# A change to a kernel

A Trainium2 kernel in raw Bass. Each change is traced through the code before it is run; then its result is given, and at the end why.

## The inputs

From the reference program:

~~~python
D_MODEL = 1024
BATCH = 1
SEQ = 512
DEPTH = 2
GRID_W = 64
CTX_LEN = 256
N_MIXERS = 2
N_ATTN_LAYERS = (DEPTH + N_MIXERS - 1) // N_MIXERS
N_RET_LAYERS = DEPTH // N_MIXERS
HEAD_DIM = 64
N_HEADS = D_MODEL // HEAD_DIM
N_KV_HEADS = N_HEADS // 4
GQA_GROUP = N_HEADS // N_KV_HEADS
WINDOW = 128
ATTN_BLOCK = 128
ATTN_PROJ = (N_HEADS + 2 * N_KV_HEADS) * HEAD_DIM
RET_HEADS = D_MODEL // 256
RET_QK_DIM = D_MODEL // RET_HEADS
RET_V_DIM = 2 * D_MODEL // RET_HEADS
RET_VWIDTH = 2 * D_MODEL
RET_CHUNK = 128
RET_PROJ = 2 * D_MODEL + 2 * RET_VWIDTH
D_FF = -(-8 * D_MODEL // (3 * 256)) * 256
ROPE_BASE = 10000.0
EPS = 1e-6
NEG_INF = -1e30
HY_WIDTH = D_MODEL // 4
HY_GROUPS = 4
ATT_WIDTH = D_MODEL // 2
ATT_HEADS = 4
ATT_HEAD_DIM = ATT_WIDTH // (2 * ATT_HEADS)
POOL_WINDOWS = (2, 4, 8, 16)
POOL_WIDTH = D_MODEL - HY_WIDTH - ATT_WIDTH
POOL_GROUP = POOL_WIDTH // len(POOL_WINDOWS)
IN_WIDTH = 3 * HY_WIDTH + 3 * ATT_WIDTH + POOL_WIDTH
ROPE_THETA = 500000.0
def setup_inputs(seed=0):
    out = dict(first_inputs(seed))
    for name, value in second_inputs(seed + 1).items():
        if name != "x":
            out[name + "_2"] = value
    return out
def setup_inputs(seed=0):
    import zlib
    import numpy as np
    out = dict(_drawn_inputs(seed))
    spreads = {}
    factors = {'norm1_g': 4.291,
     'norm2_g': 4.164,
     'attn_q_norm': 8.0,
     'attn_k_norm': 8.0,
     'attn_sink': 8.0,
     'ret_gn_g': 6.874,
     'hy_conv_b_2': 3.981,
     'hy_fb1_2': 5.807,
     'hy_freq1_2': 5.002,
     'hy_fb2_2': 4.341,
     'hy_freq2_2': 5.056,
     'att_lq1_2': 8.0,
     'att_lk1_2': 4.78,
     'att_lk2_2': 9.41,
     'att_subln_g_2': 3.531,
     'pool_b_2': 7.455,
     'pool_scale_2': 3.926,
     'moe_bgc_2': 5.582,
     'moe_bgf_2': 28.236,
     'ple_bg_2': 27.55,
     'att_lq2_2': 3.278}
    for name, (base, spread) in spreads.items():
        noise = np.random.default_rng([zlib.crc32(name.encode()), seed]).standard_normal(out[name].shape)
        drawn = base * np.exp(spread * noise) if base else spread * noise
        out[name] = jnp.asarray(drawn.astype(out[name].dtype))
    for name, factor in factors.items():
        out[name] = (out[name] * factor).astype(out[name].dtype)
    return out
~~~

## The kernel

This version passes the check below. Parts that the changes do not touch are left out, as marked.

~~~python
import itertools
import math
from contextlib import ExitStack
import numpy as np
import concourse.bass as bass
from concourse import mybir
from concourse.alu_op_type import AluOpType as ALU
F32 = mybir.dt.float32
F32R = mybir.dt.float32r
ACT = mybir.ActivationFunctionType
AX = mybir.AxisListType
P = 128
D = 1024
S = 512
# ... lines 15 to 20 left out
ROWS = 32
NUNIT = (2 * S + 16 * (ROWS - 1)) // ROWS
NQ = -(-NUNIT // 4)
EW = 6144
PLACES = (14336, 31400, 39680, 6144, 24576)
# ... lines 26 to 29 left out
PI = 3.1415925
NX = 6144
NB = 13056
NR = 18432
SW16 = [(i + 16) % 32 for i in range(32)]
SW8 = [(q + 8) % 16 if q < 16 else q for q in range(32)]
PCOLS = {}
_at = 0
def _col(name, n):
    global _at
    PCOLS[name] = (_at, n)
    _at += n
for _n, _w in (("cc", 16), ("ada_b", 96), ("n1", 16), ("n2", 16), ("qn", 1), ("kn", 1), ("sink", 16), ("dl", 8),
               ("gn", 16), ("ln0g", 8), ("ln0b", 8), ("ln1g", 16), ("ln1b", 16), ("ln2g", 16), ("ln2b", 16),
               ("cw", 36), ("cb", 12), ("hb", 4), ("fr1", 2), ("fb1", 2), ("fr2", 2), ("fb2", 2), ("sub", 2),
               ("pb", 4), ("psc", 4), ("pleb", 16), ("mb", 40)):
    _col(_n, _w)
NPRM = _at
def _plan():
    plan = [("att", 20), ("ff0", 66), ("ret", 64), ("ff1", 66)]
    for i in range(2):
        plan += [(f"win{i}", 14), (f"wqa{i}", 4), (f"wqk{i}", 0, 1), ("dft", 0, 1), (f"wqk{i}", 1, 2), ("dft", 1, 4),
                 ("idft", 4), (f"wout{i}", 8), (f"ple{i}", 10)]
    return [(name, i) for name, *n in plan for i in range(*n)]
UNITS = _plan()
def _steps():
    order = [(0, u) for u in range(4)]
    for n in range(NQ):
        if n + 1 < NQ:
            order += [(n + 1, u) for u in range(4)]
        order += [(n, 4), (n, 5)]
    return order
STEPS = _steps()
class Nothing:
    def then_inc(self, sem, by):
        return self
NOTHING = Nothing()
class Engine:
    def __init__(self, e):
        self.e, self.met, self.at = e, {}, ()
    def wait_ge(self, sem, value):
        if self.met.get(sem.name, 0) < value:
            self.met[sem.name] = value
            if self.e is not None:
                self.e.wait_ge(sem, value)
    def matmul(self, o, w, x, first, last):
        return NOTHING if self.e is None else self.e.matmul(o, w, x, start=first, stop=last)
    def transpose(self, o, x, ident):
        return NOTHING if self.e is None else self.e.transpose(o, x, ident)
    def activation(self, *a, **k):
        return NOTHING if self.e is None else self.e.activation(*a, **k)
    def tensor_copy(self, *a):
        return NOTHING if self.e is None else self.e.tensor_copy(*a)
    def tensor_tensor(self, *a):
        return NOTHING if self.e is None else self.e.tensor_tensor(*a)
    def tensor_scalar(self, *a):
        return NOTHING if self.e is None else self.e.tensor_scalar(*a)
    def scalar_tensor_tensor(self, *a):
        return NOTHING if self.e is None else self.e.scalar_tensor_tensor(*a)
    def tensor_tensor_reduce(self, *a):
        return NOTHING if self.e is None else self.e.tensor_tensor_reduce(*a)
    def reciprocal(self, o, x):
        return NOTHING if self.e is None else self.e.reciprocal(o, x)
    def reduce_max(self, o, x):
        return NOTHING if self.e is None else self.e.reduce_max(o, x, AX.X)
    def reduce_sum(self, o, x):
        return NOTHING if self.e is None else self.e.reduce_sum(o, x, AX.X)
    def memset(self, o, v):
        return NOTHING if self.e is None else self.e.memset(o, v)
    def stream_shuffle(self, o, x, mask):
        return NOTHING if self.e is None else self.e.stream_shuffle(o, x, mask)
    def dma_start(self, o, i):
        return NOTHING if self.e is None else self.e.dma_start(o, i)
    def dma_if(self, used, o, i):
        return NOTHING if self.e is None else self.e.dma_start(o, i, cond=used)
    def indirect_dma_start(self, *a):
        return NOTHING if self.e is None else self.e.indirect_dma_start(*a)
    def registers(self, name, x, n, high):
        if self.e is None:
            return [0] * n
# ... lines 110 to 118 stand in the diff
    def __init__(self, sem):
        self.sem, self.n, self.table, self.sure = sem, 0, {}, False
    def restart(self):
        self.n, self.sure = 0, True
    def done(self, *events, by=1):
        self.n += by
        for event in events:
            self.table[event] = self.n
        return self.sem, by
    def mark(self, event):
        self.table[event] = self.n
    def at(self, event):
        return self.sem, self.value(event)
    def value(self, event):
        return self.table[event] if self.sure else self.table.get(event, 0)
    def now(self):
        return self.sem, self.n
class Ring:
    def __init__(self, aps):
        self.aps, self.n, self.place, self.back, self.before = aps, 0, {}, {}, ()
    def restart(self):
        self.n = 0
    def take(self, name):
        self.place[name] = self.n
        self.n += 1
        return self.of(name)
    def of(self, name):
        return self.aps[self.place.get(name, 0) % len(self.aps)]
    def empty(self, name):
        n = self.place[name] - len(self.aps)
        return self.back.get(n, ()) if n >= 0 else self.before
    def give(self, name, *counts):
        self.back[self.place.get(name, -1)] = counts
    def behind(self, name, q):
        return self.back.get(self.place[name] + 1 + q - len(self.aps), ())
def build(nc, io, out):
    ctx = ExitStack()
    with ctx:
        def sb(name, shape, dt=F32):
            return ctx.enter_context(nc.sbuf_tensor(name, shape, dt))
        signals, rings = [], []
        def signal(name):
            signals.append(Signal(ctx.enter_context(nc.semaphore(name))))
            return signals[-1]
        def ring(aps):
            rings.append(Ring(aps))
            return rings[-1]
        XF = sb("XF", [P, NX])
        rt_at = nc.sbuf_base
        xf_at = rt_at - 4 * NX
        RT = sb("RT", [P, NR], F32R)
        RTX = nc.alloc_sbuf_tensor_at("RTX", [P, NR], F32, offset=rt_at)
        RTF = RT[:, :].bitcast(F32)
        bf_at = nc.sbuf_base
        BF = sb("BF", [P, NB])
        BFR = nc.alloc_sbuf_tensor_at("BFR", [P, NB], F32R, offset=bf_at)
        RAW = sb("RAW", [P, 2, UB * P])
        WH = sb("WH", [P, 3, UB * P], F32R)
        WL = sb("WL", [P, 3, UB * P], F32R)
        ALL = nc.alloc_sbuf_tensor_at("ALL", [P, (nc.sbuf_base - xf_at) // 4], F32, offset=xf_at)
        PRM = sb("PRM", [P, NPRM])
        IDT = sb("IDT", [P, P])
        MEAN = {n: sb(f"MEAN{n}", [P, P]) for n in (128, 512, 1024)}
        BD64 = sb("BD64", [P, P])
        SM = sb("SM", [P, 1100])
        SCR = sb("SCR", [P, 9, 512])
        IDR = sb("IDR", [P, P], F32R)
        TBL = sb("TBL", [P, 64])
        PLACE = sb("PLACE", [P, 8], mybir.dt.uint32)
        EXT = sb("EXT", [P, 4], mybir.dt.int32)
        WG = sb("WG", [P, 2, 160], F32R)
        HD = nc.dram_tensor("placed_in", (NQ * P, D), F32, kind="Internal").ap()
        OD = nc.dram_tensor("placed_out", (NQ * P, D), F32, kind="Internal").ap()
        ED = nc.dram_tensor("units", (4 * NQ, 4), mybir.dt.int32, kind="Internal").ap()
        EA = nc.dram_tensor("unit_places", (4 * NQ, 1), mybir.dt.int32, kind="Internal").ap()
        PS = ctx.enter_context(nc.psum_tensor("PS", [P, 8, 512], F32))
        PSF = PS[:, :, :].rearrange("p a b -> p (a b)")
        XS = [XF[:, 0:4096].rearrange("p (k t) -> p k t", k=8), XF[:, 4096:6144].rearrange("p (k t) -> p k t", k=8)]
        class Pair:
            def __init__(self, at, tiles, n):
# ... lines 199 to 202 left out
            def pair(self, k, c=0, n=None):
                n = self.hi.shape[2] if n is None else n
# ... lines 205 to 208 left out
        pe_done, act_done, dve_done, pool_done = (signal("s_" + n) for n in ("pe", "act", "dve", "pool"))
        prm_in, x_in, zero_out, placed, result_out = (signal(n) for n in ("l_prm", "l_x", "l_zero", "l_sc", "l_out"))
# ... lines 211 to 214 left out
        unit_in = [[signal(f"l_q{n}{z}") for z in range(2)] for n in range(NQ)]
        in_free, out_free, table_in = (signal(n) for n in ("s_in", "s_out", "l_tab"))
# ... lines 217 to 229 left out
        class Weights:
            def __init__(self):
# ... lines 232 to 239 left out
                for u, (name, i) in enumerate(UNITS):
# ... lines 241 to 256 left out
                    if p is not None:
# ... lines 258 to 269 left out
            def left_at(self, u):
                p, b = self.part_before[u], self.raw_before[u]
                return max(0 if p is None else pe_done.value(("unit", p)),
                           pe_done.value(("unit", b)) if b is not None and self.plain[b] else 0,
                           pe_done.value(("eo", 0, NQ - 1, 1)) if UNITS[u][0] == "win1" else 0)
# ... lines 275 to 277 left out
        def load_unit(sp, u):
            name, i = UNITS[u]
            r, b = W.raw[u], W.raw_before[u]
            if b is not None:
                sp.wait_ge(*(pe_done.at(("unit", b)) if W.plain[b] else W.lo_done(b)))
            if (name, i) in (("win1", 0), ("win1", 1)):
                sp.wait_ge(*pe_done.at(("eo", 0, NQ - 1, 1)))
            sp.dma_start(W.raw_aps[r], io[name][i]).then_inc(*W.raw_in[r].done(("raw", u), by=16))
        def hi_upto(act, event, last=len(UNITS)):
            while W.high < len(UNITS):
                u = W.high
                if u > last or W.left_at(u) > pe_done.value(event):
# ... lines 290 to 294 left out
                if W.part_before[u] is not None:
                    act.wait_ge(*pe_done.at(("unit", W.part_before[u])))
                act.wait_ge(*W.raw_in[W.raw[u]].at(("raw", u)))
                act.activation(hi, W.raw_aps[W.raw[u]], ACT.Copy).then_inc(*act_done.done(("hi", u)))
        def lo_upto(pool, event, last=len(UNITS)):
            while W.next_low < len(UNITS):
# ... lines 301 to 304 left out
                if u > last or W.left_at(u) > pe_done.value(event):
# ... lines 306 to 319 left out
        def next_block(pe):
            if W.b == UB:
                W.unit, W.b = next_unit(pe), 0
            w = [x[:, W.b * P:(W.b + 1) * P] for x in W.unit]
            W.b += 1
            return w
        def left():
            return [("unit", W.u)] if W.b == UB else []
        def act_constants(act, name, place, at, event):
            src = io[name]
            act.dma_start(BF[:, at:at + src.shape[1]], src).then_inc(*const_in[place].done(event, by=16))
# ... lines 331 to 335 left out
        def pe_project(pe, key, kt, parts, x, ready=None):
            outs = [take_bank(pe, key + (j,), n) for j, _, n in parts]
            for k in range(kt):
                w = next_block(pe)
                for j, _, n in parts:
                    if ready is not None:
# ... lines 342 to 347 left out
                for i, (o, (hi, lo)) in enumerate(zip(outs, xs)):
# ... lines 349 to 353 left out
        def pe_project_pair(pe, keys, parts, ready):
# ... lines 355 to 357 left out
            for i, k in itertools.product(range(len(parts)), range(8)):
                j = parts[i][0]
                for z, key in enumerate(keys):
                    if i == k == 0:
                        us.append((next_unit(pe), W.u))
                    unit, u = us[z]
# ... lines 364 to 366 left out
                    events = [key + (j,), *([("unit", u)] if i == len(parts) - 1 else [])] if k == 7 else []
                    three(pe, outs[z][i], [x[:, k * P:(k + 1) * P] for x in unit], h_pair(k, j), k == 0, k == 7, events)
        def pe_outputs(pe, key, kt, parts, x, ready, order=None):
            order = order or range(kt)
            outs = [[take_bank(pe, key + (m, j), n) for j, _, n in parts] for m in range(2)]
            for k, m in itertools.product(range(kt), range(2)):
# ... lines 373 to 380 left out
                for i, (o, (hi, lo)) in enumerate(zip(outs[m], xs)):
# ... lines 382 to 479 left out
        def free_h(eng, s):
            eng.wait_ge(*pe_done.at(("h used", s)))
# ... lines 482 to 510 left out
        def dve_residual(dve, s, m, parts, gate, before):
            for j, _, n in parts:
                dve.wait_ge(*pe_done.at((s, "out", m, j)))
                if before is not None:
# ... lines 515 to 528 left out
        def ada_row(b):
            row = (BF[:, 12288:12800], SCR[:, 8, :], RTX[:, 11264:11776])[b // 2]
            return row[:, 256 * (b % 2):256 * (b % 2) + 256]
# ... lines 532 to 543 left out
        def sp_ada(sp, a, b):
            for m in range(a, b):
                if m >= 40:
                    sp.wait_ge(*pe_done.at(("ada", m - 8)))
                elif m >= 32:
                    sp.wait_ge(*pe_done.at(("q", 7, 1)))
                elif m >= 19:
                    sp.wait_ge(*pe_done.at(("ada", m - 3)))
                elif m >= 12:
                    sp.wait_ge(*pe_done.at(("ada", m - 12)))
                sp.dma_start(ada_slot(m), io["ada0"][m]).then_inc(*ada_in[m % 12].done(("ada", m), by=16))
        def sp_ada1(sp, m):
            sp.wait_ge(*(dve_done.at(("ada1", m - 6)) if m >= 6 else dve_done.at("attention over")))
            sp.dma_start(RING1[m % 6], io["ada1"][m]).then_inc(*ada_in[m % 6].done(("ada1", m), by=16))
# ... lines 558 to 563 left out
        def pe_ada(pe):
# ... lines 565 to 575 left out
            pe_done.mark(("h used", "start"))
# ... lines 577 to 585 left out
        def act_start(act):
            act.dma_start(PRM[:, :], io["prm"]).then_inc(*prm_in.done(by=16))
            act.dma_start(IDT[:, :], io["ident"]).then_inc(*prm_in.done("all", by=16))
            act.dma_start(XF[:, :], io["xt"]).then_inc(*x_in.done("x", by=16))
# ... lines 590 to 722 left out
        def pe_head(pe, key, outs=None):
            if outs is None:
                outs = [take_bank(pe, key + (j,), n) for j, _, n in XP]
            pe_project_to(pe, outs, key, 8, XP, h_pair, h_ready("att"))
        def pe_project_to(pe, outs, key, kt, parts, x, ready, ks=None):
            for k in ks or range(kt):
# ... lines 729 to 736 left out
                for i, (o, (j, _, n)) in enumerate(zip(outs, parts)):
# ... lines 738 to 767 left out
        def act_head(act, key):
            i = HEADS.index(key)
            for j, _, n in XP:
                hi_upto(act, key + (j,))
                act.wait_ge(*pe_done.at(key + (j,)))
                if hn_before(i) is not None:
# ... lines 774 to 860 left out
        LAST = {blk: max(t for t, (b, jt) in enumerate(TILES) if b == blk) for blk in range(6)}
        def place_of(hh):
            return hh // 2 + 2 * (hh % 2)
        def pe_max(pe, g, it):
# ... lines 865 to 879 left out
            if nl:
                t = pe.matmul(PSF[:, o + 512:o + 512 + nl], w, k[:, lo * P:hi * P], True, False)
                edges = [kt for kt in range(lo, hi) if masked(blk, kt) is not None]
# ... lines 883 to 886 left out
        def pe_scores(pe, g, t):
# ... lines 888 to 898 left out
            if masked(blk, kt) is not None:
# ... lines 900 to 917 left out
        def pe_att(pe):
# ... lines 919 to 930 left out
            pe_done.mark(("unit", W.u - 1))
            pe_done.mark(("unit", W.u))
# ... lines 933 to 966 left out
            pe_done.mark(("h used", "att"))
# ... lines 968 to 999 left out
        def pe_att_out(pe, g, m):
# ... lines 1001 to 1023 left out
            if m == 7:
                pe_done.mark(("o used", g))
# ... lines 1026 to 1110 left out
        def act_fold(act, g, blk):
            o, c = OP[g][0 if blk < 4 else 1], blk * P - (0 if blk < 4 else S)
            act.wait_ge(*dve_done.at(("sv", g, blk)))
            if g:
                act.wait_ge(*pe_done.at(("o used", g - 1) if g < 3 else "heads"))
# ... lines 1116 to 1272 left out
        def pe_ff(pe, s, i, parts, following):
            rms_pe(pe, s, parts)
            for c, nf in enumerate(CHUNKS):
# ... lines 1276 to 1281 left out
                if c == len(CHUNKS) - 1:
                    pe_done.mark(("h used", s))
                pe_outputs(pe, (s, "out", c), nf, parts, lambda f, j: A_PAIR[j].pair(f),
                           lambda f, j: [pool_done.at((s, "act", c, f, j))])
                pe_done.mark((s, "a used", c))
        def act_ff(act, s, i, parts, before, following, square):
            rms_act(act, s, parts, AB[i][1][1], before)
            act_table(act, ACT.Silu)
            for c, nf in enumerate(CHUNKS):
                for f in range(nf):
# ... lines 1292 to 1305 left out
                    for j, _, n in parts:
                        act.wait_ge(*dve_done.at((s, "act", c, f, j)))
                        if c:
                            act.wait_ge(*pe_done.at((s, "a used", c - 1)))
# ... lines 1310 to 1319 left out
        def act_zero_rows(act, n):
            if n == 0:
                act.wait_ge(*dve_done.at("zero"))
            if n < NQ:
                for z in range(2):
                    act.dma_start(HD[n * P:n * P + P, 512 * z:512 * z + 512], ZERO).then_inc(*zero_out.done("all", by=16))
        def dve_ff(dve, s, i, parts, before, before_x, following, square):
            rms_dve(dve, s, parts, AB[i][1][0], AB[i][1][1], before)
            for c, nf in enumerate(CHUNKS):
# ... lines 1329 to 1361 left out
        def pool_ff(pool, s, i, parts, before):
            rms_pool(pool, s, parts, before)
            for c, nf in enumerate(CHUNKS):
# ... lines 1365 to 1394 left out
        def pe_ret(pe):
            rms_pe(pe, "ret", XP)
            for h in range(4):
# ... lines 1398 to 1403 left out
                for half in range(2):
# ... lines 1405 to 1407 left out
                    pe_done.mark(("unit", W.u - 1))
                    pe_done.mark(("unit", W.u))
# ... lines 1410 to 1430 left out
                if h == 3:
                    pe_done.mark(("h used", "ret"))
                pe_outputs(pe, ("ret", "out", h), 4, XO, lambda k, j: YP.pair(k), lambda k, j: [pool_done.at(("ry", h, k))])
                pe_done.mark(("y used", h))
        def act_ret(act):
            rms_act(act, "ret", XP, AB[1][0][1], "ff0")
            for h in range(4):
# ... lines 1438 to 1486 left out
                for e in range(4):
# ... lines 1488 to 1495 left out
                    for z in ((), (0, 1), (2,), (3,))[e]:
                        act.wait_ge(*dve_done.at(("ry", h, z)))
                        if h:
                            act.wait_ge(*pe_done.at(("y used", h - 1)))
# ... lines 1500 to 1610 left out
        def pool_ret(pool):
            rms_pool(pool, "ret", XP, "ff0")
            for h in range(4):
# ... lines 1614 to 1633 left out
                for e in range(4):
# ... lines 1635 to 1637 left out
                    if h:
                        pool.wait_ge(*pe_done.at(("y used", h - 1)))
# ... lines 1640 to 1686 left out
        def h_stage(i):
            return "ln0" if i == 0 else ("ln2", 0)
# ... lines 1689 to 1738 left out
        def pe_mix(pe, i):
# ... lines 1740 to 1753 left out
            for half in range(2):
# ... lines 1755 to 1757 left out
                pe_done.mark(("unit", W.u - 1))
                pe_done.mark(("unit", W.u))
# ... lines 1760 to 1771 left out
            pe_done.mark(("h used", h_stage(i)))
# ... lines 1773 to 1800 left out
        def pe_forward(pe, i, n, a):
# ... lines 1802 to 1816 left out
            if a:
                t.then_inc(*pe_done.done(("ft", i, m, cs), *([("unit", at)] if cs else [])))
        def pe_back(pe, i, z):
# ... lines 1820 to 1826 left out
            t.then_inc(*pe_done.done(("unit", W.u), ("back", i, z)))
# ... lines 1828 to 1913 left out
        def act_mix(act, i):
# ... lines 1915 to 1998 left out
            act.dma_start(LTB, io["c_m"]).then_inc(*const_in["c_m"].done(("c_m", i), by=16))
            act.wait_ge(*pe_done.at(("aT", i, 3, 3)))
            for z in range(2):
                act.dma_start(PTS[z], io[f"pt{i}"][:, z, :]).then_inc(*const_in[f"pt{z}"].done(("pt", i), by=16))
# ... lines 2003 to 2024 left out
        def act_rot(act, i, m, x, last=len(UNITS)):
# ... lines 2026 to 2028 left out
            if b is not None:
# ... lines 2030 to 2188 left out
        def dve_plus_alpha_h(dve, m, y, held, event):
            x = X[:, m, :]
            dve.scalar_tensor_tensor(x, HS[0].hf[:, m, :], ALPHA, y, ALU.mult, ALU.add).then_inc(*dve_done.done())
            if held is not None:
# ... lines 2193 to 2335 left out
        def pe_embed(pe, i, m):
            if m:
                pe_project(pe, ("eg", i, m), 8, XO, h_pair)
            pe_project(pe, ("ep", i, m), 2, XO, lambda k, j: PT.pair(k), lambda k, j: [pool_done.at(("pt", i, k))])
        def act_embed(act, i, m):
# ... lines 2341 to 2348 left out
            hi_upto(act, ("ep", i, m, 0))
        def dve_embed(dve, i, m):
            s = sig_ring.of(("sg", i, m))
            dve.wait_ge(*act_done.at(("sg", i, m)))
            dve.wait_ge(*pe_done.at(("ep", i, m, 0)))
            dve.tensor_tensor(s, bank.of(("ep", i, m, 0)), s, ALU.mult).then_inc(*dve_done.done())
            bank.give(("ep", i, m, 0), dve_done.now())
            dve.wait_ge(*dve_done.now())
            dve_plus_alpha_h(dve, m, s, None, ("x", ("ln2", i), m))
            sig_ring.give(("sg", i, m), dve_done.now())
        def pool_embed(pool, i, m):
            lo_upto(pool, ("eg", i, m, 0))
            lo_upto(pool, ("ep", i, m, 0))
        def pe_route(pe, i):
# ... lines 2363 to 2375 left out
            for tl in range(4):
                t = pe.transpose(o[:, 20 * tl:20 * tl + 20], LGS[0:20, tl * P:tl * P + P], IDT[0:20, 0:20])
                if tl < 2:
                    t.then_inc(*(in_free, out_free)[tl].done(("first", i)))
# ... lines 2380 to 2400 left out
            pe_done.mark(("h used", s))
# ... lines 2402 to 2431 left out
        def dve_route(dve, i):
# ... lines 2433 to 2436 left out
            def ts(o, a, c1, c2, op1, op2, *events):
                if op2 is None:
# ... lines 2439 to 2511 left out
            for n, z in enumerate((1, 2, 4, 8)):
# ... lines 2513 to 2518 left out
            for z, M in enumerate((M1s, M2s)):
                tt(M, M, QQ, ALU.mult)
                own()
                dve.reduce_sum(pos[:, 4 * z:4 * z + 4], v4(M)).then_inc(*dve_done.done())
            own()
            ts(PLACE[:, :], pos, float(P), None, ALU.mult, None, ("pos", i))
            for tl in range(4):
                dve.wait_ge(*pe_done.at(("tk", i, tl, 0)))
                dve.tensor_copy(TOK[:, tl, 0:512], bank.of(("tk", i, tl, 0))).then_inc(*dve_done.done(("tk", i, tl)))
                bank.give(("tk", i, tl, 0), dve_done.now())
            sums, upto = ZZ[0][:, 7:23], ZZ[0][:, 8:24]
            size, some, ranks = CM[:, 0:16], CM[:, 16:32], (CM[:, 32:56], QQ[:, 0:24])
            before, after = M1s[:, 0:48].rearrange("p (a e) -> p a e", a=3), M2s[:, 0:32].rearrange("p (a e) -> p a e", a=2)
            found, held = QQ[:, 24:27], QQ[:, 27:29]
            own()
            for z in ranks:
                dve.memset(z[:, 0:8], 0.0).then_inc(*dve_done.done())
            tt(size, upto, sums, ALU.subtract)
            own()
            ts(some, size, 0.0, None, ALU.is_gt, None)
            ts(ranks[0][:, 8:24], size, 0.0, None, ALU.is_gt, None)
            ts(before[:, 0, :], upto, UNIT, None, ALU.is_le, None)
            own()
            dve.scalar_tensor_tensor(before[:, 1, :], upto, UNIT, some, ALU.is_le, ALU.mult).then_inc(*dve_done.done())
            dve.scalar_tensor_tensor(before[:, 2, :], sums, UNIT, some, ALU.is_equal, ALU.mult).then_inc(*dve_done.done())
            for n, z in enumerate((1, 2, 4, 8)):
                x, y = ranks[n % 2], ranks[1 - n % 2]
                tt(y[:, 8:24], x[:, 8:24], x[:, 8 - z:24 - z], ALU.add)
                own()
            dve.reduce_sum(found, before).then_inc(*dve_done.done())
            ts(ranks[1][:, 0:1], ranks[0][:, 23:24], -1.0, None, ALU.add, None)
            own()
            tt(found[:, 1:2], found[:, 1:2], ranks[1][:, 0:1], ALU.min)
            own()
            ts(after[:, 0, :], ranks[0][:, 7:23], found[:, 1:2], -float(len(PLACES)), ALU.subtract, ALU.is_le)
            dve.scalar_tensor_tensor(after[:, 1, :], TURN, found[:, 1:2], AWAY, ALU.is_le, ALU.mult).then_inc(*dve_done.done())
            own()
            tt(after[:, 0, :], after[:, 0, :], size, ALU.mult)
            own()
            dve.reduce_sum(held, after).then_inc(*dve_done.done())
            own()
            ts(held[:, 0:1], held[:, 0:1], 0.375, MAGIC, ALU.add, ALU.add)
            ts(EXT[:, 0:1], found[:, 0:1], 15.0, None, ALU.min, None)
            ts(EXT[:, 1:2], held[:, 1:2], 0.0, None, ALU.add, None)
            ts(EXT[:, 2:3], found[:, 2:3], 0.0, None, ALU.add, None)
            own()
            ts(EXT[:, 3:4], held[:, 0:1], in_free.value(("first", i)) - MAGIC, None, ALU.add, None, ("route", i))
            dve_embed(dve, i, 4)
            dve_embed(dve, i, 5)
            dve_embed(dve, i, 6)
            dve_embed(dve, i, 7)
            dve_gates(dve, i)
        def pool_route(pool, i):
            for z in range(2):
                pool.wait_ge(*act_done.at(("pt", i, z)))
                pool.tensor_tensor(PT.lo[:, z, :], PTS[z], PT.hf[:, z, :], ALU.subtract).then_inc(*pool_done.done(("pt", i, z)))
            for m in range(4):
                pool_embed(pool, i, m)
            pool.wait_ge(*dve_done.at(("pos", i)))
            pool.wait_ge(*zero_out.at("all"))
            for tl in range(4):
                pool.wait_ge(*dve_done.at(("tk", i, tl)))
                pool.wait_ge(*act_done.at(("tk", i, tl)))
                for z in range(2):
                    rows = bass.IndirectOffsetOnAxis(PLACE[:, 4 * z + tl:4 * z + tl + 1], 0)
                    pool.indirect_dma_start(HD, rows, TOK[:, tl, :], None).then_inc(*placed.done(("sc", i), by=16))
            for m in range(4, 8):
                pool_embed(pool, i, m)
        EXR, EXA = SM[0:1, 832:1024].bitcast(mybir.dt.int32), SM[0:1, 1024:1072].bitcast(mybir.dt.int32)
        XB = [XF[:, 4096:5120], XF[:, 5120:6144]]
        XT = [flat[:, a:a + 1024].rearrange("p (k t) -> p k t", k=8) for a in (2048, 0)]
        AT = [flat[:, 1024 + 256 * z:1280 + 256 * z].rearrange("p (k t) -> p k t", k=2) for z in range(2)]
        HV = [flat[:, 3072 + 256 * z:3328 + 256 * z] for z in range(2)]
        OB = [RTX[:, 6144 + 1024 * z:7168 + 1024 * z] for z in range(2)]
        GOT = [TOK[:, z, :] for z in range(4)] + [BF[:, 10024:11048], BF[:, 11048:12072]] + XB
        COPIES = [[RTX[:, 14336 + 1024 * z:15360 + 1024 * z] for z in range(3)], [RTX[:, 17408:18432], RAW[:, 0, :], RAW[:, 1, :]]]
        def sp_experts(sp, i):
            sp.wait_ge(*dve_done.at(("route", i)))
            sp.dma_start(ED, EXT[0:4 * NQ, :]).then_inc(*table_in.done(by=16))
            sp.dma_start(EA, EXT[0:4 * NQ, 1:2]).then_inc(*table_in.done(("made", i), by=16))
            sp.wait_ge(*table_in.at(("made", i)))
            sp.dma_start(EXR, ED.rearrange("j c -> (j c)").unsqueeze(0)).then_inc(*table_in.done(by=16))
            sp.dma_start(EXA, EA.rearrange("j c -> (j c)").unsqueeze(0)).then_inc(*table_in.done(("table", i), by=16))
            sp.wait_ge(*table_in.at(("table", i)))
            sp.wait_ge(*pe_done.at(("wo", i, 7, 0)))
            for j in range(NUNIT):
                if j == 2:
                    sp.wait_ge(*pe_done.at(("ep", i, 7, 0)))
                if j == 3:
                    sp.wait_ge(*dve_done.at(("x", ("ln2", i), 7)))
                if j == 4:
# ... lines 2610 to 2618 stand in the diff
            t = STEPS.index((n, u))
            return STEPS[t - 2] if t >= 2 else None
        def copies(n, u):
            return COPIES[STEPS.index((n, u)) % 2]
        def wait_copy(eng, i, n, u):
            if u in (0, 4):
                eng.wait_ge(*unit_in[n][u // 4].at((i, n, u // 4)))
            before = step_before(n, u)
            eng.wait_ge(*pe_done.at(("step", i) + before if before else ("ep", i, 7, 0)))
        def act_copy(act, i, n, u):
            wait_copy(act, i, n, u)
            act.activation(copies(n, u)[2], ALL[:, bass.ds(act.at[n] + 1024 * u, 1024)], ACT.Copy).then_inc(
                *act_done.done(("cp", i, n, u)))
        def dve_copy(dve, i, n, u):
            wait_copy(dve, i, n, u)
            for g in range(2):
                dve.tensor_copy(copies(n, u)[g], ALL[:, bass.ds(dve.at[NQ * g + n] + 1024 * u, 1024)]).then_inc(
                    *dve_done.done(("cp", i, n, u)))
        def pe_step(pe, i, n, u, outs, x, first, last, events):
            if u in (0, 4):
                pe.wait_ge(*unit_in[n][u // 4].at((i, n, u // 4)))
            pe.wait_ge(*dve_done.at(("cp", i, n, u)))
            pe.wait_ge(*act_done.at(("cp", i, n, u)))
            for z in range(2):
                for g in range(4):
# ... lines 2644 to 2650 stand in the diff
                o = take_bank(pe, ("xt", i, n, z))
                pe.wait_ge(*xb_in[n % 2].at(("xb", i, n)))
                for q in range(4):
                    t = pe.transpose(o[:, q * P:q * P + P], XB[n % 2][:, (4 * z + q) * P:(4 * z + q + 1) * P], IDT[:, :])
                t.then_inc(*pe_done.done(("xt", i, n, z)))
        def pe_way_in(pe, i, n):
            o = take_bank(pe, ("wi", i, n))
            pe.wait_ge(*act_done.at(("xt", i, n, 1)))
            for u in range(4):
                if u == 2 and n:
                    pe_turn_hidden(pe, i, n - 1)
                k = 2 * u
                pe_step(pe, i, n, u, [o, o], [XT[n % 2][:, k, :], XT[n % 2][:, k + 1, :]], (k == 0, False), (False, k == 6),
                        ([], [("wi", i, n)] if u == 3 else []))
        def pe_turn_hidden(pe, i, n):
            o = take_bank(pe, ("at", i, n))
            pe.wait_ge(*dve_done.at(("av", i, n)))
            for q in range(2):
                t = pe.transpose(o[:, q * P:q * P + P], HV[n % 2][:, q * P:q * P + P], IDT[:, :])
            t.then_inc(*pe_done.done(("at", i, n)))
        def pe_way_out(pe, i, n):
            if n + 2 < NQ:
                pe_turn_block(pe, i, n + 2)
            o = [take_bank(pe, ("eo", i, n, z)) for z in range(2)]
            pe.wait_ge(*act_done.at(("at", i, n)))
            for f in range(2):
                x = AT[n % 2][:, f, :]
                pe_step(pe, i, n, 4 + f, o, [x, x], (f == 0, f == 0), (f == 1, f == 1),
                        [[("eo", i, n, z)] if f else [] for z in range(2)])
        def pe_experts(pe, i):
            pe.wait_ge(*table_in.at(("table", i)))
            pe.at = pe.registers(f"at{i}_", EXA[:, 0:NQ], NQ, [max(PLACES)] * NQ)
            pe_way_in(pe, i, 0)
            for n in range(NQ):
                if n + 1 < NQ:
                    pe_way_in(pe, i, n + 1)
                else:
                    pe_turn_hidden(pe, i, n)
                pe_way_out(pe, i, n)
            pe_gather(pe, i)
        GATE = [flat[:, 3584 + 128 * g:3712 + 128 * g] for g in range(8)]
        SQT = [flat[:, 1024 * z:1024 * z + 1024].rearrange("p (k t) -> p k t", k=8) for z in range(2)]
        def tokens(tl):
            return X[:, :, tl * P:tl * P + P]
        def end_name(i, role, n):
            return role, i, (n if n < 6 else n - 4) if role == "gt" else n % 2
        def end_bank(i, role, n):
            return bank.of(end_name(i, role, n))
        def pe_gather(pe, i):
            for role, n in [("gt", n) for n in range(4)] + [("mu2", 0), ("mu2", 1), ("var2", 0), ("var2", 1), ("gt", 4), ("gt", 5)]:
                bank.take((role, i, n))
            def first(role, n):
                for count in bank.empty((role, i, n)):
                    pe.wait_ge(*count)
            def rows(tl):
                for z in range(2):
                    q = 2 * tl + z
                    if tl < 3:
                        first("gt", q)
                    else:
                        pe.wait_ge(*dve_done.at(("xa", i, 1, z)))
                pe.wait_ge(*dve_done.at(("gate", i)))
                for c in range(2):
                    pe.wait_ge(*got_in[2 * tl + c].at(("g", i, tl)))
                for z in range(2):
                    o = end_bank(i, "gt", 2 * tl + z)
                    for k in range(4):
                        for g in (2 * tl, 2 * tl + 1):
                            t = pe.matmul(o[:, k * P:k * P + P], GOT[g][:, (4 * z + k) * P:(4 * z + k + 1) * P], GATE[g],
                                          g == 2 * tl, g > 2 * tl)
                    t.then_inc(*pe_done.done(("gt", i, tl, z)))
            def mean(tl):
                if tl < 2:
                    first("mu2", tl)
                else:
                    pe.wait_ge(*dve_done.at(("c2", i, tl - 2)))
                pe.wait_ge(*dve_done.at(("xa", i, tl, 1)))
                o = end_bank(i, "mu2", tl)
                for k in range(8):
                    t = pe.matmul(o[:, 0:P], MEAN[1024][:, :], X[:, k, tl * P:tl * P + P], k == 0, k == 7)
# ... lines 2731 to 2753 left out
        def act_load_block(act, i, n):
            if n < NQ:
                act.wait_ge(*placed.at(("sc", i)))
# ... lines 2757 to 2759 left out
                act.dma_start(XB[n % 2], HD[n * P:n * P + P, :]).then_inc(*xb_in[n % 2].done(("xb", i, n), by=16))
        def act_turn_block(act, i, n):
            if n == 1:
                act.wait_ge(*dve_done.at(("x", ("ln2", i), 7)))
# ... lines 2764 to 2783 left out
        def act_way_out(act, i, n):
# ... lines 2785 to 2792 left out
            act.dma_start(OD[n * P:n * P + P, :], OB[n % 2]).then_inc(*ob_out[n % 2].done(("ob", i, n), by=16))
        def act_experts(act, i):
            act.wait_ge(*table_in.at(("table", i)))
            act.at = act.registers(f"at{i}_", EXA[:, 3 * NQ:4 * NQ], NQ, [max(PLACES)] * NQ)
            for n, u in STEPS:
# ... lines 2798 to 2804 left out
                elif u == 5 and n + 1 < NQ:
                    act_way_in(act, i, n + 1)
                    if n + 2 < NQ:
                        act_turn_block(act, i, n + 2)
            act_hidden_turned(act, i, NQ - 1)
            act_way_out(act, i, NQ - 2)
            act_way_out(act, i, NQ - 1)
            if i == 0:
                act_constants(act, "c_21", "c_a", 0, ("c_2", 1))
                hi_upto(act, ("eo", i, NQ - 1, 1), unit_of("win1", 1))
            act_table(act, ACT.Sqrt)
            r = sq_ring.take(("rr", ("ln2", i), 0))
# ... lines 2817 to 2836 left out
        def act_result(act):
            g, b = ln_parts("ln2", 1)
# ... lines 2839 to 2844 left out
        def pool_result(pool):
            g, b = ln_parts("ln2", 1)
# ... lines 2847 to 2852 left out
        def sp_result(sp):
            for tl in range(4):
                for z, done in enumerate((act_done, pool_done)):
                    sp.wait_ge(*done.at(("out", tl)))
                    sp.dma_start(out[:, 4 * z:4 * z + 4, tl * P:tl * P + P], X[:, 4 * z:4 * z + 4, tl * P:tl * P + P]
                                 ).then_inc(*result_out.done("all", by=16))
            sp.wait_ge(*result_out.at("all"))
        def dve_experts(dve, i):
            dve.wait_ge(*table_in.at(("table", i)))
            dve.at = dve.registers(f"at{i}_", EXA[:, NQ:3 * NQ], 2 * NQ, [max(PLACES)] * 2 * NQ)
            for n, u in STEPS:
# ... lines 2864 to 2866 left out
                elif (n, u) == (NQ - 1, 4):
# ... lines 2868 to 2870 left out
            r = sq_ring.of(("rr", ("ln2", i), 0))
            def add(tl):
                for z in range(2):
                    x = X[:, 4 * z:4 * z + 4, tl * P:tl * P + P]
                    dve.wait_ge(*pe_done.at(("gt", i, tl, z)))
                    dve.wait_ge(*dve_done.at(("x", ("ln2", i), 7)))
# ... lines 2877 to 2885 left out
            def inverse(tl):
                a = r[:, tl * P:tl * P + P]
                dve.wait_ge(*act_done.at(("root2", i, tl)))
                dve.reciprocal(a, a).then_inc(*dve_done.done(("rr", ("ln2", i), 0), ("rr2", i, tl)))
# ... lines 2890 to 2905 left out
        def dve_gates(dve, i):
            for tl in range(4):
                for c, w in enumerate((w1, w2)):
# ... lines 2909 to 2926 left out
        def pool_experts(pool, i):
            for n in (NQ - 2, NQ - 1):
                pool.wait_ge(*ob_out[n % 2].at(("ob", i, n)))
            pool.wait_ge(*pe_done.at(("xt", i, NQ - 1, 1)))
            for tl in range(4):
                for z in range(2):
                    g = 2 * tl + z
                    rows = bass.IndirectOffsetOnAxis(PLACE[:, 4 * z + tl:4 * z + tl + 1], 0)
                    pool.indirect_dma_start(GOT[g], None, OD, rows).then_inc(*got_in[g].done(("g", i, tl), by=16))
            if i == 0:
                lo_upto(pool, ("eo", i, NQ - 1, 1), unit_of("win1", 1))
# ... lines 2938 to 2950 left out
        def act_program(act):
# ... lines 2952 to 2961 left out
            for i in range(2):
# ... lines 2963 to 2966 left out
                if i == 0:
                    act_norms(act, ("ln2", i), ln_parts("ln2", i)[1], ("ln1", i))
            act_result(act)
        def dve_program(dve):
# ... lines 2971 to 2977 left out
            for i in range(2):
# ... lines 2979 to 2982 left out
                if i == 0:
                    dve_norms(dve, ("ln2", i), *ln_parts("ln2", i), ("ln1", i))
        def pool_program(pool):
# ... lines 2986 to 2991 left out
            for i in range(2):
# ... lines 2993 to 2996 left out
                if i == 0:
                    pool_layer_norm(pool, ("ln2", i), ("ln1", i))
            pool_result(pool)
        def sp_program(sp):
            ada_after = {0: (12, 16), 3: (16, 19), 7: (19, 32), 18: (32, 48)}
            sp_ada(sp, 0, 12)
            first = UNITS.index(("ff0", 0))
            for u, (name, i) in enumerate(UNITS):
                load_unit(sp, u)
                if name.startswith("ple") and i == 9:
                    sp_experts(sp, int(name[3:]))
                if u in ada_after:
                    sp_ada(sp, *ada_after[u])
                if 0 <= u - first - 4 < 48:
                    sp_ada1(sp, u - first - 4)
            sp_result(sp)
        for _ in range(2):
# ... lines 3014 to 3026 left out
def shape_constants():
# ... lines 3028 to 3091 left out
    place = np.array([PLACES[e % len(PLACES)] for e in range(16)])
    c["c_m"] = np.concatenate([lower, (p % NQ + p // NQ / 4)[:, None], np.arange(16)[None] + np.zeros((P, 1)),
# ... lines 3094 to 3110 left out
def _rows(v):
    return np.broadcast_to(v.reshape(1, -1), (P, v.size))
# ... lines 3113 to 3116 left out
def layouts(a):
# ... lines 3118 to 3138 left out
    for n, (at, w) in PCOLS.items():
# ... lines 3140 to 3160 left out
    for i in range(2):
# ... lines 3162 to 3179 left out
        g[f"moe{i}"] = cat([w.reshape(16, 4, P, 1024), a["moe_w2_2"][i].reshape(16, 2, P, 1024)], 1).transpose(
# ... lines 3181 to 3188 left out
def kernel(**inputs):
# ... lines 3190 to 3194 left out
    arrays, io = {}, {}
    for name, v in layouts(a).items():
        arrays[f"in_{name}"] = v
        io[name] = nc.dram_tensor(f"in_{name}", v.shape, mybir.dt.from_np(v.dtype), kind="ExternalInput").ap()
    out = nc.dram_tensor("out_0", (P, 8, S), F32, kind="ExternalOutput").ap()
    build(nc, io, out)
# ... lines 3201 to 3203 left out
~~~

## The check

Each version is built for the chip and then run in the instruction-level simulator with its race detector on. The run must end, and the outputs must be finite and agree with the reference within bounds. A version can fail by a data race, a semaphore race, a deadlock, NaN or inf, wrong values, a read of memory that it has not written, or a refusal by the build. The simulator fills memory that was never written with NaN and refuses most reads of bytes that still belong to an earlier tile.

## Change 1, to the kernel above

~~~diff
--- before.py
+++ after.py
@@ -110,9 +110,6 @@
         regs = [self.e.alloc_register(f"{name}{z}") for z in range(n)]
         self.e.reg_load(regs if n > 1 else regs[0], x)
         return [self.e.snap(r, min_val=0, max_val=h) for r, h in zip(regs, high)]
-    def wait_count(self, sem, value):
-        if self.e is not None:
-            self.e.wait_ge(sem, value)
     def value_load(self, x, low, high):
         return 0 if self.e is None else self.e.value_load(x, min_val=low, max_val=high)
 class Signal:
@@ -2610,9 +2607,9 @@
                     sp.wait_ge(*placed.at(("sc", i)))
                 c = 4 * (j % 4 * NQ + j // 4)
                 row, to, new = sp.registers(f"unit{i}_{j}_", EXR[:, c:c + 3], 3, (15, max(PLACES), 1))
-                free = sp.value_load(EXR[:, c + 3:c + 4], 1, 2 * NQ + 2)
                 for z, (a, n, sem) in enumerate(((0, 4096, in_free), (4096, 2048, out_free))):
-                    sp.wait_count(sem.sem, free)
+                    if j >= len(PLACES):
+                        sp.wait_ge(*sem.at(("used", i, (j - len(PLACES)) // 4)))
                     sp.dma_if(new, ALL[:, bass.ds(to + a, n)], io[f"moe{i}"][bass.ds(row, 1), :, a:a + n].rearrange(
                         "a p f -> (a p) f")).then_inc(*unit_in[j // 4][z].done((i, j // 4, z), by=16))
         def step_before(n, u):
@@ -2644,7 +2641,7 @@
                     w = copies(n, u)[g - 1][:, 512 * z:512 * z + 512] if g else ALL[:, bass.ds(pe.at[n] + 1024 * u + 512 * z, 512)]
                     t = pe.matmul(outs[z][32 * g:32 * g + 32, :], x[z][:, 32 * g:32 * g + 32], w, first[z], last[z])
                     if z and not g and u in (3, 5):
-                        t.then_inc(*(in_free if u == 3 else out_free).done())
+                        t.then_inc(*(in_free if u == 3 else out_free).done(("used", i, n)))
                 t.then_inc(*pe_done.done(*events[z], *([("step", i, n, u)] if z else [])))
         def pe_turn_block(pe, i, n):
             for z in range(2):
~~~

### Trace

1. The diff, hunk by hunk.
 - Hunk 1 removes `wait_count`, a wait on a count held in a register.
 - Hunk 2 (`sp_experts`) drops the `value_load` of `EXR[:, c + 3:c + 4]`. The run-time wait on `in_free`/`out_free` becomes a fixed one: for j >= 5, event `("used", i, (j - 5) // 4)`. It guards the loads into `ALL[:, to + a ...]`, a = 0 (way in) and a = 4096 (way out).
 - Hunk 3 (`pe_step`) names the existing increments at u = 3 and u = 5 `("used", i, n)`.

2. Names and counts. NUNIT = (1024 + 496) // 32 = 47, NQ = 12, `len(PLACES)` = 5. `in_free` and `out_free` each get one `("first", i)` increment, then one per block. For i = 0, first = 1 and used n = 2 + n. For i = 1, first = 14 and used n = 15 + n, so the last is 26, which equals the old upper limit `2 * NQ + 2`. The largest index asked for is (46 - 5) // 4 = 10, which exists. `value` reads the table with a default until `restart` sets `sure`, so a name that is waited on before it is produced resolves in the second pass. The removed method's only printed caller is the removed line.

3. Could a place be overwritten too early? The place is `PLACES[e % len(PLACES)]`, indexed by the rank of a nonempty expert. Unit j of rank r replaces rank r - 5. Ranks r - 4 to r - 1 each hold at least one unit before j, so the old tenant's last unit is at most j - 5, in block (j - 5) // 4 or earlier. At the increment, the g = 0 matmul has read `ALL` directly. The matmuls for g = 1..3 read `copies`, whose completion PE has already waited for through `("cp", i, n, u)`. TensorE matmuls complete in program order, as the Trainium skill's TensorE page states. The new wait is strong enough, and no overwrite comes from it.

4. Units 0..4 lose their wait on the first count. They still follow the `("table", i)`, `("wo", i, 7, 0)`, `("ep", i, 7, 0)` and `("x", ("ln2", i), 7)` waits. The start of the j = 4 branch is left out. Nothing printed shows this removal opening a hazard.

5. Is the new wait too strong? SP's order is, for each j, wait `in_free`, way-in DMA, wait `out_free`, way-out DMA, then the next j. j = 0..4 pass without these waits. At j = 5, block (5 - 5) // 4 = 0, so SP needs `in_free` >= 2 and then `out_free` >= 2.
 - The `in_free` part: used 0 comes from `pe_way_in(pe, i, 0)` at u = 3, which needs `unit_in[0][0]` = 64 from units 0..3. These are issued, so this part is met.
 - The `out_free` part: used 0 comes from `pe_way_out(pe, i, 0)` at u = 5.

6. PE's order in `pe_experts`: `pe_way_in(pe, i, 0)`, then for n = 0 `pe_way_in(pe, i, n + 1)` and only afterwards `pe_way_out(pe, i, n)`. The way in of block 1 begins with `pe.wait_ge(*unit_in[n][u // 4].at((i, n, u // 4)))` for n = 1, u = 0. That event is recorded by units j = 4, 5, 6, 7, each by 16, and `done` overwrites the entry, so the value is 64.

7. At this point SP has issued the way-in DMAs of j = 4 and j = 5 only, so `unit_in[1][0]` can reach 32. SP sits at j = 5, z = 1, on `out_free` >= 2. PE sits in way in 1 on `unit_in[1][0]` >= 64, before the matmul that would make `out_free` 2. Units 6 and 7 are behind SP's wait. Neither can move. ACT and DVE follow `STEPS`, which also places (1, 0..3) before (0, 4), and their copies wait for the same 64.

8. Could a false `new` let SP through? The wait precedes `dma_if` and does not depend on `new`, so the cycle exists for any routing. The old code's count came from `held`, the sizes of ranks at least five back. For j = 5 with experts of about two units each, no such rank exists and the count is just `first`, so the old version passed SP here. A middle trip, j = 13, would ask for block 2 while PE needs units up to 15: the same shape. The last trip, j = 46, asks for block 10, whose way out follows way in 11, which needs units 44..46.

9. Weighing: the fixed wait protects the places but ties `out_free` of block n to loads that way in n + 1 needs first. The cycle is certain on every schedule in the first experts pass, before wrong data can arise. The forecast is a hang, with SP at j = 5 and PE at way in 1.

Verdict before the run: it deadlocks (chance of passing: 3 in 100).

### Result

The version deadlocked.

~~~text
DeadlockException: Deadlock detected!
simulate(): machine quiescent with 5 timeline(s) still parked — deadlock:
  Core 0: SP waits for PE, PE waits for SP.
  Core 0: SP is stuck at I-34156 (FusedRegOps, just before kernel.py:104): s_out (Sem163) is 1 and must be >= 2. PE I-21439 (Matmult, kernel.py:76) would add 1, but comes 73 instructions after I-21300, where PE is stuck; 24 more instructions would add to it.
  Core 0: PE is stuck at I-21300 (EventSemaphore, just before kernel.py:76): l_q10 (Sem140) is 32 and must be >= 64. SP I-1013 (DMACopy, kernel.py:104) would add 16, but comes 6 instructions after I-34156, where SP is stuck; 5 more instructions would add to it.
  Core 0: ACT is stuck at I-7105 (EventSemaphore, just before kernel.py:80): l_q10 (Sem140) is 32 and must be >= 64. SP I-1013 (DMACopy, kernel.py:104) would add 16, but comes 6 instructions after I-34156, where SP is stuck; 5 more instructions would add to it.
  Core 0: DVE is stuck at I-29665 (EventSemaphore, just before kernel.py:82): l_q10 (Sem140) is 32 and must be >= 64. SP I-1013 (DMACopy, kernel.py:104) would add 16, but comes 6 instructions after I-34156, where SP is stuck; 5 more instructions would add to it.
  Core 0: PL is stuck at I-33816 (EventSemaphore, just before kernel.py:106): l_ob0 (Sem116) is 0 and must be >= 96. ACT I-7179 (DMACopy, kernel.py:102) would add 16, but comes 28 instructions after I-7105, where ACT is stuck; 11 more instructions would add to it.
~~~

## Trying a fix

Steps 5 to 7 found it: `s_out` at 1 of 2 is SP at j = 5; `l_q10` at 32 of 64 is PE in way in 1. SP must issue a block's way-in loads before the `out_free` waits that guard its way-out loads.

~~~diff
--- before.py
+++ after.py
@@ -2600,4 +2600,6 @@
             sp.wait_ge(*pe_done.at(("wo", i, 7, 0)))
             for j in range(NUNIT):
+                if j % 4 == 0:
+                    block = []
                 if j == 2:
                     sp.wait_ge(*pe_done.at(("ep", i, 7, 0)))
@@ -2608,9 +2610,13 @@
                 c = 4 * (j % 4 * NQ + j // 4)
                 row, to, new = sp.registers(f"unit{i}_{j}_", EXR[:, c:c + 3], 3, (15, max(PLACES), 1))
-                for z, (a, n, sem) in enumerate(((0, 4096, in_free), (4096, 2048, out_free))):
-                    if j >= len(PLACES):
-                        sp.wait_ge(*sem.at(("used", i, (j - len(PLACES)) // 4)))
+                block.append((j, row, to, new))
+                if j % 4 < 3 and j < NUNIT - 1:
+                    continue
+                parts = enumerate(((0, 4096, in_free), (4096, 2048, out_free)))
+                for (z, (a, n, sem)), (b, row, to, new) in itertools.product(parts, block):
+                    if b >= len(PLACES):
+                        sp.wait_ge(*sem.at(("used", i, (b - len(PLACES)) // 4)))
                     sp.dma_if(new, ALL[:, bass.ds(to + a, n)], io[f"moe{i}"][bass.ds(row, 1), :, a:a + n].rearrange(
-                        "a p f -> (a p) f")).then_inc(*unit_in[j // 4][z].done((i, j // 4, z), by=16))
+                        "a p f -> (a p) f")).then_inc(*unit_in[b // 4][z].done((i, b // 4, z), by=16))
         def step_before(n, u):
             t = STEPS.index((n, u))
~~~

Way-in loads of block m now need only way in m - 1; its way-out loads need way out m - 1, whose preceding way in m is already fed. No wait looks ahead, the short last block included. Each half keeps its own guard, so the overwrite proof stands. The new risk is register pressure: SP holds three values for each of four units, 12 at once, while DVE already holds 24. A pass is likely. Chance of passing: 85 in 100.

The patched version passed the check.

The run confirms that grouping by block ends the hang with the fixed waits kept; the patched version was not run on a chip. The word "only" in the forecast leaves out SP's own order: the way-in loads of block m also stand behind the way-out waits of block m - 1, which need way out m - 2. PE reaches that right after way in m - 1, which is already fed, so still no wait looks ahead. The patch cures the fault but adds some order: the loads of units 0 and 1 now follow the j = 2 and j = 3 waits, and those of unit 2 the j = 3 wait. `dve_route` still fills `EXT[:, 3:4]`, and `sp_experts` still copies it through `ED` to `EXR`, but no printed line takes a wait count from it now. It could be cleaned up if the event `("route", i)`, which that write records, moves to the last write that is kept.

## Why change 1 failed

The rule comes from the code's own queue order: a wait on SP must not need work that needs DMAs behind it on SP. Before the change the run-time count `free` stood there, taken from `held`, instead of a block fixed by j alone. A chip would hang as well (not run): the Trainium skill's page on debugging hangs lists unsatisfiable semaphore waits as a cause.

The trace in hindsight. Steps 5 to 7 decided it. One wording in step 6 is off: `pe_way_in` takes a bank and waits for `("xt", i, n, 1)` first, and the wait on `unit_in` that it quotes comes after that, in the first `pe_step`. The finding is the same, since the messages show PE stuck on `l_q10`.

Step 4 is false where it says "The start of the j = 4 branch is left out". It is printed: `if j == 4:` is the last line listed before the part that stands in the diff, and the first context line of the second hunk is its body, `sp.wait_ge(*placed.at(("sc", i)))`. Step 4 is also wrong that units 0..4 all follow the four waits it names: in the failing version units 0 and 1 are issued before the `("ep", i, 7, 0)` wait at j = 2, and units 0 to 2 before the `("x", ("ln2", i), 7)` wait at j = 3.

In step 8 what is said of the last trip is true but makes no cycle: at j = 46 the way-in loads of 44, 45 and 46 have all been issued before the `out_free` wait. In that block it is j = 45 that would wait with unit 46 behind it. Step 8's old count for j = 5 rests on assumed expert sizes, which are not printed, and step 2's second-pass claim rests partly on the left-out loop at the end of `build`.

The patched version keeps the same fixed blocks, so its pass bears out step 3's finding that the wait is strong enough, for the routing that was run.

To carry over. When a wait on a load queue is added, moved or given another count, check whether the consumer reaches that increment without any load issued later on the same queue, using the consumer's real order of phases.
